# A change to a kernel

A Trainium2 kernel in raw Bass. Each change is traced through the code before it is run; then its result is given, and at the end why.

## The inputs

From the reference program:

~~~python
D_MODEL = 1024
BATCH = 1
SEQ = 256
DEPTH = 2
DEC_BATCH = 8
DEC_SEQ = 1
PAST_LEN = 2048
PAGE_SIZE = 128
N_EVEN = (DEPTH + 1) // 2
N_ODD = DEPTH // 2
MIX_A = D_MODEL // 2
MIX_B = D_MODEL - MIX_A
HG_HEAD_DIM = 128
HG_HEADS = MIX_A // HG_HEAD_DIM
GDN_HEAD_DIM = 128
GDN_HEADS = MIX_B // GDN_HEAD_DIM
GDN_CONV = 4
POOL_WINDOWS = (2, 4, 8, 16)
POOL_GROUPS = len(POOL_WINDOWS)
POOL_GROUP_DIM = D_MODEL // POOL_GROUPS
POOL_BUF = max(POOL_WINDOWS) - 1
D_FF = ((8 * D_MODEL // 3 + 127) // 128) * 128
IN_EVEN = 4 * MIX_A + 4 * MIX_B + 2 * GDN_HEADS
HG_CHUNK = 32
GDN_CHUNK = 64
EPS = 1e-6
kernel_name = 'hybrid_hgrn2_gdn_pool_decoder_step'
~~~

The reference program's inputs, by name, type and shape:

~~~text
x_prompt: float32 [1, 256, 1024]
x_sample: float32 [8, 1, 1024]
state_hgrn: float32 [1, 8, 4, 128, 128]
state_gdn: float32 [1, 8, 4, 128, 128]
state_gdn_conv: float32 [1, 8, 3, 1536]
state_pool: float32 [1, 8, 15, 1024]
hgrn_lb: float32 [1, 512]
w_in_even: float32 [1, 1024, 4104]
hgrn_norm_w: float32 [1, 128]
gdn_conv_w: float32 [1, 4, 1536]
gdn_a_log: float32 [1, 4]
gdn_dt_bias: float32 [1, 4]
gdn_norm_w: float32 [1, 128]
w_out_even: float32 [1, 1024, 1024]
pool_w_in: float32 [1, 1024, 1024]
pool_w_group: float32 [1, 4, 256, 256]
pool_scale: float32 [1, 1024]
norm_ffn1: float32 [2, 1024]
ffn1_w_gate: float32 [2, 1024, 2816]
ffn1_w_up: float32 [2, 1024, 2816]
ffn1_w_down: float32 [2, 2816, 1024]
norm_mix: float32 [2, 1024]
norm_ffn2: float32 [2, 1024]
ffn2_w_gate: float32 [2, 1024, 2816]
ffn2_w_up: float32 [2, 1024, 2816]
ffn2_w_down: float32 [2, 2816, 1024]
final_norm: float32 [1024]
~~~

## The kernel

This version passes the check below. Parts that the changes do not touch are left out, as marked.

~~~python
from contextlib import ExitStack
import numpy as np
import concourse.bass as bass
from concourse import mybir
F32 = mybir.dt.float32
F32R = mybir.dt.float32r
BF16 = mybir.dt.bfloat16
U16 = mybir.dt.uint16
ALU = mybir.AluOpType
ACT = mybir.ActivationFunctionType
P = 128
EPS = 1e-6
PROMPT, NSAMP = 256, 8
TOK = PROMPT + NSAMP
CH = PROMPT // P
D, DFF = 1024, 2816
KD, KF = D // P, DFF // P
BLK = 256
NB = DFF // BLK
# ... lines 20 to 22 left out
CT = 3 * MIX // P
WINDOWS = (2, 4, 8, 16)
PBUF = max(WINDOWS) - 1
PAD = PBUF + 1
# ... lines 27 to 31 left out
READ = {1: 4, 2: 5, 4: 6, 5: 7}
# ... lines 33 to 39 left out
S_FFN = [0, FFN_SLOTS + 40, 2 * FFN_SLOTS + 40, 3 * FFN_SLOTS + 48]
# ... lines 41 to 46 left out
def build(nc, A, O_):
# ... lines 48 to 50 left out
    (y_prompt, y_sample, hg_p, gdn_p, conv_p, pool_p, hg_s, gdn_s, conv_s, pool_s) = O_
    FFN_W = [(f1g[0], f1u[0], f1d[0]), (f2g[0], f2u[0], f2d[0]),
             (f1g[1], f1u[1], f1d[1]), (f2g[1], f2u[1], f2d[1])]
    FFN_NORM = [0, 2, 3, 5]
    ctx = ExitStack()
    with ctx:
        def sb(name, shape, dt=F32, on=None):
            return (on or ctx).enter_context(nc.sbuf_tensor(name, shape, dt))
# ... lines 59 to 63 left out
        x = sb("x", [P, KD, TOK])
        hn = sb("hn", [P, KD, TOK])
        rstd = sb("rstd", [P, TOK])
        ident = sb("ident", [P, P])
        mean_w = sb("mean_w", [P, P])
        ones = sb("ones", [P, P])
        upper = sb("upper", [P, P])
        strict = sb("strict", [P, P])
# ... lines 72 to 77 stand in the diff
        with ExitStack() as ffn_space:
            x_hi = sb("x_hi", [P, KD, TOK], F32R, ffn_space)
            x_lo = sb("x_lo", [P, KD, TOK], F32R, ffn_space)
            a_hi = sb("a_hi", [P, KF, TOK], F32R, ffn_space)
# ... lines 82 to 84 left out
        XH = sb("XH", [P, KD * TOK])
        XL = sb("XL", [P, KD * TOK])
        HS1, HS2, TOTS = XL[:, 0:512], XL[:, 512:1024], XL[:, 1024:2048]
        PT = sb("PT", [P, 32, TOK])
        C = sb("C", [P, CT, TOK])
        O = sb("O", [P, KD, TOK])
        DEC = sb("DEC", [P, 8, P])
        AT = sb("AT", [P, 8, P])
        with ExitStack() as xw_space:
            xw_hi = sb("xw_hi", [P, KD, TOK], F32R, xw_space)
            xw_lo = sb("xw_lo", [P, KD, TOK], F32R, xw_space)
# ... lines 96 to 103 left out
        VN = sb("VN", [P, 8, P])
# ... lines 105 to 110 left out
        PTf = PT[:, :, :].rearrange("p a b -> p (a b)")
        QP, KS = PTf[:, 16 * TOK:16 * TOK + 1024], PTf[:, 16 * TOK + 1024:16 * TOK + 2048]
        ATT = PTf[:, 16 * TOK + 2048:16 * TOK + 3072].rearrange("p (i n) -> p i n", n=P)
        HVT = PTf[:, 0:1024].rearrange("p (i n) -> p i n", n=P)
        HKT = PTf[:, 1024:2048].rearrange("p (i n) -> p i n", n=P)
        GG = sb("GG", [P, 4, TOK])
        SBUFS = sb("SBUFS", [P, 2, NSAMP, P])
# ... lines 118 to 131 left out
        VM = sb("VM", [96, NSAMP, P], F32R)
        fold = sb("fold", [96, 32])
        headm = sb("headm", [96, HEADS])
        diagm = sb("diagm", [96, NSAMP])
        WV = sb("WV", [P, 5, 32])
        CB = sb("CB", [P, CT, 24])
        SMALL = sb("SMALL", [P, 384])
        cnt = sb("cnt", [P, 4, 16])
        rinv = sb("rinv", [P, 3])
# ... lines 141 to 143 left out
        ps = ctx.enter_context(nc.psum_tensor("ps", [P, 8, 512], F32))
# ... lines 145 to 151 left out
        (hi_done, lo_done, used, silu_done, prod_done, ahi_done, alo_done, res_done,
         x_done, sq_done, ss_done, root_done, rstd_done, xwhi_done, xwlo_done,
         gate_done, sg_done, p_ready, const_done,
         par_in, x_T, pooled, dve_chain, act_chain, pool_chain) = [sem(n) for n in (
             "hi_done", "lo_done", "used", "silu_done", "prod_done", "ahi_done",
             "alo_done", "res_done", "x_done", "sq_done", "ss_done", "root_done", "rstd_done",
             "xwhi_done", "xwlo_done", "gate_done", "sg_done", "p_ready", "const_done", "par_in",
             "x_T", "pooled", "dve_chain",
             "act_chain", "pool_chain")]
        stage_sem = {}
        def st(name):
            if name not in stage_sem:
# ... lines 164 to 169 stand in the diff
        rstd2 = rstd[:, :].unsqueeze(1).broadcast_to([P, 2, TOK])
        def group_w(half):
            return (DEC, AT)[half][:, :, :].rearrange("p a b -> p (a b)").rearrange("p (a n) -> p a n", n=256)
        def tile_of(n, z):
# ... lines 174 to 183 left out
        def mixer_space_free(eng):
            eng.wait_ge(st("stored"), 16 * 3)
# ... lines 186 to 190 left out
        def _(sp):
            def load(s, src, i=None):
                if s >= RAW:
                    sp.wait_ge(lo_done, v(s - RAW + 1, i, 8))
                sp.dma_start(raw[:, s % RAW, :], src).then_inc(raw_in[s % RAW], 16)
            def cols(w, half, c0):
                return w[half * 512:(half + 1) * 512, :].rearrange("(k p) n -> p k n", p=P)[:, :, bass.ds(c0, BLK)]
            def load4(s, src, i=None):
                if s >= RAW:
                    sp.wait_ge(lo_done, v(s - RAW + 1, i, 8))
                sp.dma_start(raw[:, s % RAW, :].rearrange("p (k n) -> p k n", k=4), src)\
                    .then_inc(raw_in[s % RAW], 16)
            def ffn(n):
# ... lines 204 to 207 left out
                with sp.Fori(0, NB // 2) as i:
# ... lines 209 to 214 left out
                with sp.Fori(0, (KF - 6) // 8) as i:
                    for q in range(8):
                        load(s1 + 6 + q, wd[bass.ds(i * (8 * P) + (6 + q) * P, P), :], i)
            for c in range(2):
                sp.dma_start(PTf[:, c * D:(c + 1) * D], x_prompt[0, c * P:(c + 1) * P, :]).then_inc(st(f"x_in{c}"), 16)
            for src, r in rows[4:]:
                sp.dma_start(prow[8 * r:8 * r + 8, :], src.rearrange("(k p) -> k p", p=P)).then_inc(par_in, 16)
            ffn(0)
            for n, b in enumerate(PROJ):
                for half in range(2):
                    load4(S_PROJ + 2 * n + half, cols(w_in[0], half, b * BLK))
            for q, (n, half) in enumerate(WO):
                load4(S_WOUT + q, cols(w_out[0], half, n * BLK))
            ffn(1)
            ffn(2)
# ... lines 230 to 242 stand in the diff
                for q in range(lo, hi):
                    tick(S_PROJ + q)
            def tap0(c0):
                act.wait_ge(p_ready, c0 // 2 + 2 if c0 == 8 else (2 if c0 == 4 else 4))
                for c in range(c0, c0 + 4):
                    w = C_CONV + (CONV - 1) * CT + c
                    ins = A.activation(C[:, c, 0:PROMPT], PT[:, 16 + c, 0:PROMPT], ACT.Identity, scale=par[:, w:w + 1])
# ... lines 250 to 254 left out
            A.copy(CB[:, :, :], ps[:, 6, 0:CT * 24].rearrange("p (c r) -> p c r", c=CT)).then_inc(st("conv_hist"), 1)
# ... lines 256 to 260 left out
            link(A.activation(GB[:, 3, :], GB[:, 1, :], ACT.Exp, scale=-1.0))
# ... lines 262 to 269 left out
            A.activation(C[:, 0:8, :], C[:, 0:8, :], ACT.Silu).then_inc(st("conv_silu"), 1)
            slots(14, 15)
            act.wait_ge(st("conv_silu"), 1)
            A.activation(hn[:, :, :], C[:, 0:8, :], ACT.Square).then_inc(st("norm_sq"), 1)
            slots(15, 16)
            act.wait_ge(st("tok_T"), 1)
            A.copy(SMALL[:, 0:32], ps[:, 6, 0:32]).then_inc(st("gb_tok"), 1)
            act.wait_ge(st("gb_rows_mm"), 1)
            A.activation(SMALL[:, 96:128], ps[:, 7, 0:32], ACT.Exp)
            A.copy(SMALL[:, 128:160], ps[:, 7, 32:64]).then_inc(st("bs"), 1)
            act.wait_ge(st("cum_mm"), 2)
            A.activation(QE[:, :, :], psA[:, 4:8, :], ACT.Exp)
            A.activation(SMALL[:, 64:72], psA[:, :, P - 1], ACT.Exp).then_inc(st("ebl"), 1)
            slots(16, 18)
            act.wait_ge(st("ncum"), 1)
            A.activation(SMALL[:, 48:56], SMALL[:, 40:48], ACT.Exp, scale=-1.0).then_inc(st("ebt"), 1)
# ... lines 286 to 288 left out
            A.activation(RN[:, :], ps[:, 7, 0:TOK], ACT.Sqrt, bias=eps[:, 0:1]).then_inc(st("norm_root"), 1)
            slots(18, 22)
            act.wait_ge(st("conv"), 2)
            A.activation(C[:, 8:12, :], C[:, 8:12, :], ACT.Silu).then_inc(st("conv_silu"), 1)
# ... lines 293 to 315 left out
            A.copy(VT[:, :, :], psB).then_inc(st("tiles_copied"), 1)
# ... lines 317 to 322 left out
            A.copy(READS, ps[:, 6, :]).then_inc(st("read_rows"), 1)
# ... lines 324 to 326 left out
            A.copy(HVT, psD).then_inc(st("tiles_copied"), 1)
            act.wait_ge(st("samp_vn"), 1)
            A.copy(KVH[:, 0, :].rearrange("p (h b) -> p h b", h=4), C[:, 4:8, PROMPT:TOK])
            A.copy(KVH[:, 1, :], WV[:, 0, :]).then_inc(st("kv_hi"), 1)
# ... lines 331 to 333 left out
            for l in range(1, LEVELS):
# ... lines 335 to 337 left out
                A.copy(half_cols(Xf, l, 0), half_cols(psAf, l, 0)).then_inc(st("inv_xc"), 1)
# ... lines 339 to 346 left out
                if l == LEVELS - 1:
                    gates[1]()
                    act.wait_ge(st("gates"), 1)
                    A.activation(PT[:, 12:16, :], PT[:, 12:16, :], ACT.Identity, scale=par[:, C_HGN:C_HGN + 1])
                    A.activation(PT[:, 28:32, :], PT[:, 28:32, :], ACT.Identity, scale=par[:, C_GDN:C_GDN + 1])\
# ... lines 352 to 354 left out
                if l < LEVELS - 1:
                    act.wait_ge(st("inv_u"), l)
                    A.copy(U[:, :, :], psC).then_inc(st("inv"), 1)
            act.wait_ge(st("tiles_T"), 5)
            A.copy(HKT, psC).then_inc(st("tiles_copied"), 1)
            act.wait_ge(st("hs_mm"), 1)
            A.copy(HS1, ps[:, 2, :]).then_inc(st("hs1"), 1)
            act.wait_ge(st("s1_mm"), 1)
            A.copy(S1[:, :, :], psA[:, 0:4, :]).then_inc(st("s1"), 1)
            act.wait_ge(st("ho_mm"), 1)
            samples_stored(act, (2, 3))
            A.copy(O[:, 0:4, 0:PROMPT], psC.rearrange("p (h c) t -> p h (c t)", h=4)).then_inc(st("o_copied"), 1)
# ... lines 367 to 372 left out
            A.activation(RN[:, :], ps[:, 0, 0:TOK], ACT.Sqrt, bias=eps[:, 0:1], scale=1.0 / DH).then_inc(st("norm_root"), 1)
            act.wait_ge(st("o_mm"), 1)
            A.copy(O[:, 4:8, 0:P], psA[:, 0:4, :])
            A.copy(O[:, 4:8, P:2 * P], psA[:, 4:8, :]).then_inc(st("o_copied"), 1)
# ... lines 377 to 379 left out
            A.activation(RN2[:, :], ps[:, 6, 0:TOK], ACT.Sqrt, bias=eps[:, 0:1], scale=1.0 / DH).then_inc(st("norm_root"), 1)
            samples_stored(act, (4, 5))
            for k in range(KD):
                if k % 4 == 0:
                    act.wait_ge(st("o_norm"), 2 * (k // 4) + 2)
                A.copy(x_hi[:, k, :], O[:, k, :]).then_inc(st("o_hi"), 1)
# ... lines 386 to 390 left out
        def odd_scalar(act, tick, norm, root):
            tick(S_PIN)
            root(4)
            for q in range(1, 4):
# ... lines 395 to 403 stand in the diff
            chain = [0]
            def link(ins):
                chain[0] += 1
                ins.then_inc(act_chain, 1)
                act.wait_ge(act_chain, chain[0])
            def tick(s, i=None):
# ... lines 410 to 415 left out
                nc.scalar.copy(w_hi[:, w % SPL, :], raw[:, w % RAW, :]).then_inc(hi_done, 1)
            def square(n, z, d):
                act.wait_ge(x_done, 8 * n + z + 1)
                nc.scalar.activation(hn[:, d, :], x[:, d, :], ACT.Square).then_inc(sq_done, 1)
            def scaled(n, d):
                out = parts(n)[0][:, d, :] if n < 6 else XH[:, d * TOK:(d + 1) * TOK]
# ... lines 422 to 431 stand in the diff
            def ffn(n):
                s0, b0 = S_FFN[n], NB * n
                def silu(b, i=None):
                    act.wait_ge(gate_done, v(b + 1, i, 2))
# ... lines 436 to 438 left out
                def round_a(b, i=None):
                    act.wait_ge(prod_done, v(b + 1, i, 2))
                    f = 2 * (b - b0) if i is None else i * 4 + 2 * (b - b0)
                    nc.scalar.copy(a_hi[:, bass.ds(f, 2), :], pr[:, :, :]).then_inc(ahi_done, 1)
                def blk(b, i=None):
                    s = s0 + 4 * (b - b0)
                    tick(s, i)
                    if b > b0:
                        round_a(b - 1, i)
                    elif n:
                        root(FFN_NORM[n])
                    tick(s + 1, i)
# ... lines 451 to 456 stand in the diff
                with act.Fori(0, NB // 2) as i:
                    blk(b0 + 1, i)
                    blk(b0 + 2, i)
                s1 = s0 + 4 * NB
                tick(s1)
                round_a(b0 + NB - 1)
# ... lines 463 to 471 left out
            act.dma_start(PTf[0:NSAMP, 2 * D:3 * D], x_sample[:, 0, :]).then_inc(st("x_in2"), 16)
            for src, r in rows[:4]:
                act.dma_start(prow[8 * r:8 * r + 8, :], src.rearrange("(k p) -> k p", p=P)).then_inc(par_in, 16)
            for z in range(1, KD, 2):
                act.wait_ge(x_T, z + 1)
                nc.scalar.copy(x[:, z, :], ps[:, z, 0:TOK]).then_inc(st("x_odd"), 1)
            act.wait_ge(st("par_T"), 1)
            nc.scalar.copy(par[:, 0:C_CONV], ps[:, 0, TOK:TOK + C_CONV]).then_inc(st("par_ok"), 1)
# ... lines 480 to 482 left out
            act.wait_ge(x_done, 8)
            scaled(0, 0)
            act.wait_ge(raw_in[0], 16)
            for y in range(2):
                nc.scalar.copy(w_hi[:, 0, y * 512:(y + 1) * 512], raw[:, 0, y * 512:(y + 1) * 512])\
                    .then_inc(hi_done if y else st("hi_half"), 1)
            scaled(0, 1)
            scaled(0, 2)
            tick(1 - LEAD)
            for d in range(3, KD):
                scaled(0, d)
            tick(2 - LEAD)
            for d in range(KD):
                square(0, d, d)
            act.wait_ge(st("par_T"), 2)
            nc.scalar.copy(par[:, C_CONV:NPAR], ps[:, 4, C_CONV:NPAR]).then_inc(st("par_ok"), 1)
            ffn(0)
            even_scalar(act, tick, link, norm, root)
            mixer_space_free(act)
# ... lines 502 to 517 stand in the diff
                for q in range(lo, hi):
                    tick(S_PROJ + q)
                    if q % 2 == 0 and q > 4:
                        evac(q // 2 - 1)
            def tap(c0, j):
                back = CONV - 1 - j
                for c in range(c0, c0 + 4):
                    w = C_CONV + j * CT + c
                    ins = V.scalar_tensor_tensor(C[:, c, back:PROMPT], PT[:, 16 + c, 0:PROMPT - back],
                                                 par[:, w:w + 1], C[:, c, back:PROMPT], ALU.mult, ALU.add)
# ... lines 528 to 537 left out
            V.tensor_tensor(WAB[:, :, :], WAB[:, :, :], par[:, 8:16].unsqueeze(2).broadcast_to([P, KD, 8]), ALU.mult)\
# ... lines 539 to 546 left out
            link(V.tensor_tensor(GB[:, 7, :], ps[0:8, 7, 0:TOK], rstd[0:8, :], ALU.mult))
            V.tensor_scalar(GB[:, 0, :], GB[:, 7, :], ab8[:, 0:1], None, ALU.add).then_inc(st("gate_rows"), 1)
# ... lines 549 to 555 left out
            link(V.tensor_tensor(GB[:, 2, :], GB[:, 2, :], GB[:, 4, :], ALU.add))
# ... lines 557 to 603 left out
            V.tensor_scalar(SMALL[:, 40:48], ps[:, 6, 32:40], -1.0, None, ALU.mult).then_inc(st("ncum"), 1)
# ... lines 605 to 637 left out
            V.tensor_tensor(QE[:, :, :], QE[:, :, :], C[:, 0:4, P:2 * P], ALU.mult).then_inc(st("gdn_in"), 1)
# ... lines 639 to 642 left out
            V.tensor_tensor(hb(kq), C[:, 4:8, smp], C[:, 0:4, smp], ALU.mult).then_inc(st("samp_kq"), 1)
# ... lines 644 to 654 left out
            def kv_parts(y, keys, values):
# ... lines 656 to 663 left out
                V.tensor_tensor(hb(v3[:, 1, :]), values, hb(hi[:, 1, :]), ALU.subtract).then_inc(st("kv3"), 1)
# ... lines 665 to 692 left out
            V.tensor_tensor(WV[:, 3, :], SMALL[:, 192:224], SMALL[:, 224:256], ALU.mult).then_inc(st("samp_kq"), 1)
# ... lines 694 to 699 left out
            V.tensor_tensor(vn, tmp2, SMALL[:, 128:160], ALU.mult).then_inc(st("samp_vn"), 1)
# ... lines 701 to 704 left out
            def level_update(l):
                half = 1 << l
# ... lines 707 to 735 left out
            def new_state(j):
                dve.wait_ge(st("samp_dec"), j + 1)
                dve.wait_ge(st("samp_outer"), j + 1)
                V.tensor_tensor(SV(j), SV(j), psD, ALU.add).then_inc(st("samp_new"), 1)
# ... lines 740 to 776 left out
            V.tensor_tensor(O[:, 4:8, smp], hb(rdq), hb(WV[:, 2, :]), ALU.add).then_inc(st("so"), 1)
            V.tensor_tensor(O[:, 0:4, smp], hb(ps[:, 7, 0:32]), hb(WV[:, 4, :]), ALU.add).then_inc(st("so"), 1)
# ... lines 779 to 784 left out
            V.tensor_tensor(HS2, HS2, ps[:, 3, :], ALU.add).then_inc(st("hs2"), 1)
# ... lines 786 to 789 left out
            V.tensor_tensor(VT[:, 4:8, :], VT[:, 4:8, :], VN[:, 4:8, :], ALU.subtract).then_inc(st("rhs1"), 1)
# ... lines 791 to 794 left out
            link(V.tensor_tensor(S2[:, :, :], S1[:, :, :], SMALL[:, 68:72].unsqueeze(2).broadcast_to([P, 4, P]),
                                 ALU.mult))
            def gated(y):
# ... lines 798 to 808 left out
                for k in range(4 * y, 4 * y + 4):
                    dve.wait_ge(st("o_hi"), k + 1)
                    V.tensor_tensor(x_lo[:, k, :], O[:, k, :], x_hi[:, k, :].bitcast(F32), ALU.subtract)\
# ... lines 812 to 815 left out
            V.tensor_tensor(S2[:, :, :], S2[:, :, :], psB[:, 4:8, :], ALU.add).then_inc(st("s2"), 1)
# ... lines 817 to 829 left out
        def odd_vector(dve, tick, link, residual, root_inverse):
            V = nc.vector
            W = PAD + TOK
            up = PTf[:, 0:KD * W].rearrange("p (k t) -> p k t", k=KD)
            wa = PTf[:, KD * W:2 * KD * W].rearrange("p (k t) -> p k t", k=KD)
            wb = PTf[:, 2 * KD * W:3 * KD * W].rearrange("p (k t) -> p k t", k=KD)
            dve.wait_ge(x_done, 8 * 5)
            tick(S_PIN)
            root_inverse(4)
# ... lines 839 to 845 stand in the diff
                dve.wait_ge(used, S_PIN + 2 * m + 2)
                z = (2 * m + 2) % 8
                V.tensor_tensor(up[:, pair, PAD:], ps[:, z:z + 2, 0:TOK], rstd2, ALU.mult).then_inc(st("pool_u"), 1)
                dve.wait_ge(st("pool_u"), m + 1)
                if m < 3:
                    tick(S_PIN + 2 * m + 2)
                src, dst = up, wa
                for step in range(gi + 1):
                    back = 1 << step
                    lo = 2 * back - 1
                    link(V.tensor_tensor(dst[:, pair, lo:end], src[:, pair, lo:end], src[:, pair, lo - back:end - back],
                                         ALU.add))
                    src, dst = dst, (wb if dst is wa else wa)
                win = src[:, pair, PAD:PAD + PROMPT]
                u = up[:, pair, PAD:PAD + PROMPT]
                out = hn[:, pair, :]
                V.scalar_tensor_tensor(out[:, :, 16:PROMPT], win[:, :, 16:], 1.0 / w, u[:, :, 16:], ALU.mult,
                                       ALU.subtract)
                us = up[:, pair, PAD + PROMPT:]
                hs = SMALL[:, 64 + 16 * gi:80 + 16 * gi].rearrange("p (k b) -> p k b", k=2)
# ... lines 866 to 874 stand in the diff
            residual(par[:, C_SCALE:C_SCALE + 8], lambda d: (st("group_done"), GROUPS.index(d // 2) + 1), 5)
        @block.vector
        def _(dve):
            chain = [0]
            def link(ins):
                chain[0] += 1
                ins.then_inc(dve_chain, 1)
                dve.wait_ge(dve_chain, chain[0])
            def tick(s, i=None):
# ... lines 884 to 887 left out
                nc.vector.tensor_tensor(w_lo[:, w % SPL, :], raw[:, w % RAW, :],
                                        w_hi[:, w % SPL, :].bitcast(F32), ALU.subtract).then_inc(lo_done, 1)
            def residual(scale, ended, n=None, tiles=range(KD)):
                for z in tiles:
                    d = tile_of(n, z)
                    dve.wait_ge(*ended(d))
                    sc = scale if isinstance(scale, float) else scale[:, d:d + 1]
                    nc.vector.scalar_tensor_tensor(x[:, d, :], ps[:, (z + 2) % 8 if n == 5 else d, 0:TOK], sc, x[:, d, :], ALU.mult, ALU.add)\
                        .then_inc(x_done, 1)
                    if n is not None and n < 6 and z > tiles[0]:
                        weighted(n, z - 1)
                if n is not None and n < 6:
                    weighted(n, tiles[-1])
            def weighted(n, z):
# ... lines 902 to 904 left out
                nc.vector.scalar_tensor_tensor(lo[:, d, :], x[:, d, :], par[:, 8 * n + d:8 * n + d + 1],
                                               hi[:, d, :].bitcast(F32), ALU.mult, ALU.subtract)\
                    .then_inc(xwlo_done, 1)
            def root_inverse(n):
                dve.wait_ge(root_done, n + 1)
                nc.vector.reciprocal(rstd[:, :], rstd[:, :]).then_inc(rstd_done, 1)
                dve.wait_ge(rstd_done, n + 1)
            def ffn(n):
                s0, b0 = S_FFN[n], NB * n
                def gate(b, i=None):
                    dve.wait_ge(used, v(s0 + 4 * (b - b0) + 2, i, 8))
                    if b > b0:
                        dve.wait_ge(alo_done, v(b, i, 2))
                    st4 = 4 * ((b - b0 + (n == 3)) % 2)
# ... lines 919 to 923 left out
                def prod(b, i=None):
                    dve.wait_ge(sg_done, v(b + 1, i, 2))
                    dve.wait_ge(used, v(s0 + 4 * (b - b0) + 4, i, 8))
# ... lines 927 to 959 left out
                dve.wait_ge(alo_done, b0 + NB)
# ... lines 961 to 965 left out
                residual(0.5, lambda d: (res_done, 7 * n + d + 1) if d < KD - 1 else (used, s1 + KF), FFN_NORM[n] + 1)
                tick(s1 + KF - 1)
            nc.vector.memset(mean_w[:, :], 1.0 / D).then_inc(const_done, 1)
            nc.vector.memset(eps[:, :], EPS)
            nc.vector.memset(ones[:, :], 1.0).then_inc(const_done, 1)
            dve.wait_ge(st("consts"), 1)
            link(nc.vector.tensor_tensor(fold[:, :], ident[0:96, 0:32], ident[0:96, 32:64], ALU.add))
            link(nc.vector.tensor_tensor(fold[:, :], fold[:, :], ident[0:96, 64:96], ALU.add))
            f3 = fold[:, :].rearrange("p (h b) -> p h b", h=4)
            nc.vector.tensor_tensor(headm[:, :], f3[:, :, 0], f3[:, :, 1], ALU.add)
            link(nc.vector.tensor_tensor(diagm[:, :], f3[:, 0, :], f3[:, 1, :], ALU.add))
            for b in range(2, NSAMP):
                if b < 4:
                    nc.vector.tensor_tensor(diagm[:, :], diagm[:, :], f3[:, b, :], ALU.add)
                ins = nc.vector.tensor_tensor(headm[:, :], headm[:, :], f3[:, :, b], ALU.add)
                if b < NSAMP - 1:
                    link(ins)
            for gi, w in enumerate(WINDOWS):
                link(nc.vector.memset(cnt[:, gi, :], 1.0 / w))
                for t in range(w - 1):
                    ins = nc.vector.memset(cnt[:, gi, t:t + 1], 1.0 / (t + 1))
                link(ins)
            for z in range(0, KD, 2):
                dve.wait_ge(x_T, z + 1)
                nc.vector.tensor_copy(x[:, z, :], ps[:, z, 0:TOK]).then_inc(x_done, 2)
            dve.wait_ge(x_done, 8)
            dve.wait_ge(st("par_ok"), 1)
            weighted(0, 0)
            for y in range(2):
                dve.wait_ge(*((hi_done, 1) if y else (st("hi_half"), 1)))
                nc.vector.tensor_tensor(w_lo[:, 0, y * 512:(y + 1) * 512], raw[:, 0, y * 512:(y + 1) * 512],
                                        w_hi[:, 0, y * 512:(y + 1) * 512].bitcast(F32), ALU.subtract)\
# ... lines 998 to 1001 left out
            for d in range(3, KD):
                weighted(0, d)
            tick(2 - LEAD)
            ffn(0)
            even_vector(dve, tick, link, residual, weighted, root_inverse)
            mixer_space_free(dve)
# ... lines 1008 to 1022 stand in the diff
            for q in range(2):
                blk_slot(S_PROJ + 2 + q, q, 0)
            def slots(lo, hi):
                for q in range(lo, hi):
# ... lines 1027 to 1035 left out
            for c in range(CT):
                ins = tr(ps[:, 6, c * 24:(c + 1) * 24], ROWS2[0:24, c * P:(c + 1) * P], ident[0:24, 0:24])
            ins.then_inc(st("conv_hist_T"), 1)
            pe.wait_ge(st("wab"), 1)
            for k in range(KD):
                ins = mm(ps[0:8, 7, 0:TOK], WAB[:, k, :], x[:, k, :], start=k == 0, stop=k == KD - 1)
# ... lines 1042 to 1045 left out
            for c in range(CT):
                ins = tr(ps[0:11, 4 + c // 4, c % 4 * P:(c % 4 + 1) * P], PT[:, 16 + c, PROMPT - 3:TOK], ident[:, :])
# ... lines 1048 to 1052 left out
            for c in range(2):
                for y, row in ((0, 5), (1, 6)):
                    ins = tr(ps[:, 6, 16 * c + 8 * y:16 * c + 8 * y + 8], GB[:, row, c * P:(c + 1) * P], ident[0:8, 0:8])
            ins.then_inc(st("tok_T"), 1)
            pe.wait_ge(st("gate_rows"), 3)
            mm(ps[:, 7, 0:64], ones[0:8, :], SMALL[0:8, 256:320], start=True, stop=True).then_inc(st("gb_rows_mm"), 1)
            slots(16, 17)
            pe.wait_ge(st("gb_tok"), 1)
            gt = SMALL[:, 0:32].rearrange("p (c y j) -> p c y j", c=2, y=2)
            mm(ps[:, 6, 32:40].rearrange("p (c h) -> p c h", c=2), upper[:, :], gt[:, :, 0, 0:4], start=True,
               stop=True).then_inc(st("cum_mm"), 1)
            for i, (c, h) in enumerate(ch):
                ins = mm(psA[:, i, :], gt[:, c, 0, h:h + 1].broadcast_to([P, P]), upper[:, :], start=True, stop=True)
# ... lines 1066 to 1249 left out
            for h in range(4):
                mm(psA[:, h, :], VN[:, h, :], DEC[:, h, :], start=True, stop=True)
            for h in range(4):
                mm(psA[:, 4 + h, :], S1[:, h, :], QE[:, h, :], start=True, stop=False)
                ins = mm(psA[:, 4 + h, :], VN[:, 4 + h, :], DEC[:, 4 + h, :], start=False, stop=True)
            ins.then_inc(st("o_mm"), 1)
            pe.wait_ge(st("so"), 2)
            for h in range(4):
                ins = mm(psB[:, 4 + h, :], KT[:, 4 + h, :], VN[:, 4 + h, :], start=True, stop=True)
# ... lines 1259 to 1262 left out
            for q, (n, half) in enumerate(WO):
# ... lines 1264 to 1269 left out
                for k4 in range(4):
                    k = 4 * half + k4
                    pe.wait_ge(st("o_lo"), k + 1)
                    for j in range(2):
                        ins = three(ps[:, 2 * n + j, 0:TOK], s, k4 * BLK + j * P, x_hi[:, k, :], x_lo[:, k, :],
                                    k == 0, k == KD - 1)
                ins.then_inc(used, 1)
        def odd_tensor(pe, mm, three, first_slots, xw_slot):
            tr = nc.tensor.transpose
            W = PAD + TOK
            up = PTf[:, 0:KD * W].rearrange("p (k t) -> p k t", k=KD)
# ... lines 1281 to 1283 left out
            for d in range(KD):
# ... lines 1285 to 1287 left out
            for q in range(2, 8):
                banks = (2 * (q // 2) + 2) % 8
                if banks == sum_bank(4) and q % 2 == 0:
                    pe.wait_ge(root_done, 5)
                    pe.wait_ge(st("hist_sums"), 1)
                elif q % 2 == 0:
                    pe.wait_ge(x_done, 8 * 4 + banks + 2)
# ... lines 1295 to 1313 stand in the diff
            def three(out, s, c0, hi, lo, first, last):
                wh = w_hi[:, s % SPL, c0:c0 + P]
                wl = w_lo[:, s % SPL, c0:c0 + P]
                mm(out, wh, hi, start=first, stop=False)
                mm(out, wh, lo, start=False, stop=False)
                return mm(out, wl, hi, start=False, stop=last)
            def blk_slot(s, half, banks, i=None, k_wait=None, hi=x_hi, lo=x_lo, order=range(KD)):
                pe.wait_ge(lo_done, v(s + 1, i, 8))
                for k in order[4 * half:4 * half + 4]:
# ... lines 1323 to 1329 left out
            def xw_slot(s, half, banks, n=None, i=None):
                order = ORDER5 if n == 5 else range(KD)
                blk_slot(s, half, banks, i, n is not None and (lambda k: (xwlo_done, 8 * n + order.index(k) + 1)),
                         *parts(n), order)
            def norm(n):
                alone = POOLED[n] < KD
                if alone:
                    pe.wait_ge(sq_done, 8 * n + KD)
                    mm(ps[:, sum_bank(n), 0:TOK], mean_w[:, :], hn[:, KD - 1, :], start=True, stop=False)
# ... lines 1339 to 1341 left out
            def first_slots(s, banks, n):
                pe.wait_ge(x_done, 8 * n + (4 if n == 5 else banks + 2))
# ... lines 1344 to 1346 left out
            def opening(banks):
# ... lines 1348 to 1358 left out
                nc.tensor.transpose(ps[:, 4, 0:NPAR], prow[0:NPAR, :], ident[0:NPAR, 0:NPAR]).then_inc(st("par_T"), 1)
# ... lines 1360 to 1362 left out
            def ffn(n):
                s0, b0, nn = S_FFN[n], NB * n, FFN_NORM[n]
                def blk(b, i=None):
                    s = s0 + 4 * (b - b0)
                    banks = 4 * ((b - b0 + (n == 3)) % 2)
                    if b:
                        pe.wait_ge(silu_done, v(b, i, 2))
                    if b == b0:
# ... lines 1371 to 1376 left out
                    if b == b0:
                        pe.wait_ge(x_done, 8 * nn + 8)
                    xw_slot(s + 2, 0, banks + 2, nn if b == b0 and nn == 5 else None, i)
                    xw_slot(s + 3, 1, banks + 2, nn if b == b0 and nn == 5 else None, i)
                if n:
                    blk(b0)
                else:
# ... lines 1384 to 1389 stand in the diff
                s1 = s0 + 4 * NB
                def down(f, ds, i=None):
                    hi, lo = (a_hi[:, f, :], a_lo[:, f, :]) if i is None else \
                        [a[:, bass.ds(i * 8 + f, 1), :].rearrange("p a t -> p (a t)") for a in (a_hi, a_lo)]
# ... lines 1394 to 1397 left out
                pe.wait_ge(alo_done, b0 + NB - 1)
# ... lines 1399 to 1401 left out
                pe.wait_ge(prod_done, b0 + NB)
# ... lines 1403 to 1412 left out
                pe.wait_ge(alo_done, b0 + NB)
                for d in range(KD):
                    ins = down(KF - 2, [d])
                    if d == KD - 1:
                        ins.then_inc(used, 1)
                    down(KF - 1, [d]).then_inc(res_done if d < KD - 1 else used, 1)
# ... lines 1419 to 1422 left out
            for c in (2, 0, 1):
                n = P if c < CH else NSAMP
                pe.wait_ge(st(f"x_in{c}"), 16)
                for d in range(KD):
                    ins = nc.tensor.transpose(ps[:, d, c * P:c * P + n],
                                              PTf[0:n, c * D + d * P:c * D + (d + 1) * P], ident[0:n, 0:n])
# ... lines 1429 to 1431 left out
            pe.wait_ge(x_done, 2)
            nc.tensor.transpose(ps[:, 0, TOK:TOK + C_CONV], prow[0:C_CONV, :], ident[0:C_CONV, 0:C_CONV])\
                .then_inc(st("par_T"), 1)
            pe.wait_ge(const_done, 2)
            pe.wait_ge(x_done, 6)
# ... lines 1437 to 1451 left out
            pe.wait_ge(x_done, 8 * 6 + 7)
# ... lines 1453 to 1457 left out
            pe.wait_ge(x_done, 8 * 7)
            back(0, 1).then_inc(st("y_T"), 1)
# ... lines 1460 to 1464 left out
            for c in range(1, 3):
                back(c, 1).then_inc(st("y_T"), 1)
        @block.gpsimd
        def _(pool):
            G = nc.gpsimd
            n_chain = [0]
            def link(ins):
                n_chain[0] += 1
                ins.then_inc(pool_chain, 1)
                pool.wait_ge(pool_chain, n_chain[0])
# ... lines 1475 to 1479 left out
            pool.dma_start(prow[C_HGN:C_HGN + 1, :], hgn).then_inc(st("conv_par_in"), 16)
            pool.dma_start(prow[C_GDN:C_GDN + 1, :], gdn_n).then_inc(st("conv_par_in"), 16)
# ... lines 1482 to 1486 left out
            def sum_squares(n):
                acc = hn[:, tile_of(n, 0), :]
                pool.wait_ge(sq_done, 8 * n + 1)
                for z in range(1, POOLED[n]):
                    pool.wait_ge(sq_done, 8 * n + z + 1)
                    ins = G.tensor_tensor(acc, acc, hn[:, tile_of(n, z), :], ALU.add)
                    if z < POOLED[n] - 1:
                        link(ins)
                ins.then_inc(pooled, 1)
# ... lines 1496 to 1530 left out
            def store(dst, src):
                outs[0] += 16
                pool.dma_start(dst, src).then_inc(st("stored"), 16)
            store(conv_s[0, :, 0:CONV - 2, :], state_conv[0, :, 1:CONV - 1, :])
            store(pool_s[0, :, 0:PBUF - 1, :], state_pool[0, :, 1:PBUF, :])
            sum_squares(1)
            pool.wait_ge(x_done, 8 * 2)
# ... lines 1538 to 1571 left out
            store(gdn_p[0, 0].rearrange("h k v -> k h v"), S2[:, :, :])
            sum_squares(2)
            sum_squares(3)
            for half in range(2):
                pool.dma_start(group_w(half), pool_grp[0, 2 * half:2 * half + 2]
                               .rearrange("g (k p) n -> p (g k) n", p=P)).then_inc(st("grp_in"), 16)
            samples_stored(pool, (0, 1))
# ... lines 1579 to 1589 stand in the diff
        "hgrn_norm_w", "gdn_conv_w", "gdn_a_log", "gdn_dt_bias", "gdn_norm_w", "w_out_even", "pool_w_in",
        "pool_w_group", "pool_scale", "norm_ffn1", "ffn1_w_gate", "ffn1_w_up", "ffn1_w_down", "norm_mix",
        "norm_ffn2", "ffn2_w_gate", "ffn2_w_up", "ffn2_w_down", "final_norm"]
_OUTS = [(1, PROMPT, D), (NSAMP, 1, D), (1, 1, HEADS, DH, DH), (1, 1, HEADS, DH, DH), (1, 1, CONV - 1, 3 * MIX),
         (1, 1, PBUF, D), (1, NSAMP, HEADS, DH, DH), (1, NSAMP, HEADS, DH, DH), (1, NSAMP, CONV - 1, 3 * MIX),
         (1, NSAMP, PBUF, D)]
# ... lines 1596 to 1599 left out
    arrays, ins, outs = {}, [], []
# ... lines 1601 to 1609 left out
~~~

## The check

Each version is built for the chip and then run in the instruction-level simulator with its race detector on. The run must end, and the outputs must be finite and agree with the reference within bounds. A version can fail by a data race, a semaphore race, a deadlock, NaN or inf, wrong values, a read of memory that it has not written, or a refusal by the build. The simulator fills memory that was never written with NaN and refuses most reads of bytes that still belong to an earlier tile.

## Change 1, to the kernel above

~~~diff
--- before.py
+++ after.py
@@ -72,6 +72,7 @@
         lvl = sb("lvl", [P, 2 * LEVELS + 1, P], BF16)
         par = sb("par", [P, NPAR])
         eps = sb("eps", [P, 1])
+        seed = sb("seed", [P, 1])
         WAB = sb("WAB", [P, KD, 8])
         SEL = sb("SEL", [P, 4, NSAMP])
         ab8 = sb("ab8", [8, 8])
@@ -164,6 +165,7 @@
                 stage_sem[name] = sem(name)
             return stage_sem[name]
         prow = PTf[:, 3 * D:3 * D + P]
+        PROW = VN[:, 0:2, :].rearrange("p i n -> p (i n)")
         rows = [(n_ffn1[0], 0), (n_mix[0], 1), (n_ffn2[0], 2), (n_ffn1[1], 3), (n_mix[1], 4), (n_ffn2[1], 5),
                 (n_fin, 6), (pool_scale[0], 7)]
         block = ctx.enter_context(nc.Block())
@@ -230,13 +232,16 @@
             for q in range(8):
                 load4(S_PIN + q, cols(pool_in[0], q % 2, (3 - q // 2) * BLK))
             ffn(3)
-            for c in range(3):
-                sp.wait_ge(st(f"y_ok{c % 2}"), c // 2 + 1)
-                if c < CH:
-                    sp.dma_start(y_prompt[0, c * P:(c + 1) * P, :], PTf[:, c * D:(c + 1) * D]).then_inc(st("y_out"), 16)
-                else:
-                    sp.dma_start(y_sample[:, 0, :], PTf[0:NSAMP, c * D:(c + 1) * D]).then_inc(st("y_out"), 16)
-            sp.wait_ge(st("y_out"), 16 * 3)
+            for half in range(2):
+                cols_y = slice(half * 512, (half + 1) * 512)
+                for c in range(CH):
+                    sp.wait_ge(st(f"y_ok{c}"), half + 1)
+                    sp.dma_start(y_prompt[0, c * P:(c + 1) * P, cols_y], PTf[:, c * D + half * 512:c * D + half * 512 + 512])\
+                        .then_inc(st("y_out"), 16)
+            for c in range(2):
+                sp.wait_ge(st(f"y_ok{c}"), 3)
+            sp.dma_start(y_sample[:, 0, :], PTf[0:NSAMP, 2 * D:3 * D]).then_inc(st("y_out"), 16)
+            sp.wait_ge(st("y_out"), 16 * 5)
         def even_scalar(act, tick, link, norm, root):
             A = nc.scalar
             def slots(lo, hi):
@@ -395,9 +400,6 @@
                 tick(S_PIN + q)
             for q in range(4, 8):
                 tick(S_PIN + q)
-            act.wait_ge(st("prow_T"), 1)
-            nc.scalar.copy(C[0:23, 0:4, 0:256], ps[0:23, 0:2, :].rearrange("p b (i n) -> p (b i) n", n=256))\
-                .then_inc(st("prow"), 1)
             norm(5)
         @block.scalar
         def _(act):
@@ -422,10 +424,17 @@
                 nc.scalar.activation(out, x[:, d, :], ACT.Identity,
                                      scale=par[:, 8 * n + d:8 * n + d + 1]).then_inc(xwhi_done, 1)
             def norm(n, tiles=range(KD)):
+                if tiles[0] == 0:
+                    nc.scalar.activation(seed[:, :], eps[:, 0:1], ACT.Sqrt)
                 for z in tiles:
                     d = tile_of(n, z)
-                    square(n, z, d)
-                    scaled(n, d)
+                    if n == 6:
+                        square(n, z, d)
+                        scaled(n, d)
+                    else:
+                        act.wait_ge(x_done, 8 * n + z + 1)
+                        scaled(n, d)
+                        square(n, z, d)
             def root(n):
                 act.wait_ge(ss_done, n + 1)
                 nc.scalar.activation(rstd[:, :], ps[:, sum_bank(n), 0:TOK], ACT.Sqrt, bias=eps[:, 0:1]).then_inc(root_done, 1)
@@ -451,6 +460,9 @@
                     if b == 0:
                         root(FFN_NORM[n])
                     tick(s + 2, i)
+                    if (n, b) == (3, b0):
+                        act.wait_ge(st("prow_T"), 1)
+                        nc.scalar.copy(PROW, ps[:, 3, 0:256]).then_inc(st("prow"), 1)
                     silu(b, i)
                     tick(s + 3, i)
                 blk(b0)
@@ -502,16 +514,15 @@
             ffn(1)
             ffn(2)
             odd_scalar(act, tick, norm, root)
-            act.wait_ge(st("stored"), 16 * 5)
             ffn(3)
             root(6)
             act.wait_ge(rstd_done, 7)
-            for c in (0, 2):
-                n = P if c < CH else NSAMP
-                act.wait_ge(st("y_T"), c + 1)
-                nc.scalar.activation(PTf[0:n, c * D:(c + 1) * D].rearrange("p (a b) -> p a b", a=2),
-                                     ps[0:n, 2 + 2 * c:4 + 2 * c, :], ACT.Identity, scale=rinv[0:n, c:c + 1])\
-                    .then_inc(st(f"y_ok{c % 2}"), 1)
+            act.wait_ge(st("y_T"), 1)
+            for half in range(2):
+                nc.scalar.activation(PTf[:, half * 512:(half + 1) * 512], ps[:, 2 + half, :], ACT.Identity,
+                                     scale=rinv[:, 0:1]).then_inc(st("y_ok0"), 1)
+            nc.scalar.activation(PTf[0:NSAMP, 2 * D:2 * D + 512], ps[0:NSAMP, 6, :], ACT.Identity,
+                                 scale=rinv[0:NSAMP, 2:3]).then_inc(st("y_ok0"), 1)
         def even_vector(dve, tick, link, residual, weighted, root_inverse):
             V = nc.vector
             def slots(lo, hi):
@@ -839,7 +850,8 @@
             link(V.memset(up[:, :, 0:PAD], 0.0))
             tick(S_PIN + 1)
             dve.wait_ge(st("pool_hist"), 1)
-            V.tensor_copy(SMALL[:, 64:128], ps[:, 1, 0:64]).then_inc(st("hist_sums"), 1)
+            V.tensor_tensor(SMALL[:, 64:128].rearrange("p (g n) -> p g n", g=4), ps[:, 1, 0:64].rearrange("p (g n) -> p g n", g=4),
+                            cnt[:, :, 15:16].broadcast_to([P, 4, 16]), ALU.mult).then_inc(st("hist_sums"), 1)
             end = PAD + PROMPT
             for m, gi in enumerate(GROUPS):
                 pair, w = slice(2 * gi, 2 * gi + 2), WINDOWS[gi]
@@ -866,9 +878,8 @@
                 V.tensor_tensor(out[:, :, 0:16], win[:, :, 0:16],
                                 cnt[:, gi, :].unsqueeze(1).broadcast_to([P, 2, 16]), ALU.mult)
                 dve.wait_ge(st("hist_sums"), 1)
-                link(V.tensor_tensor(hs, hs, us, ALU.add))
-                V.tensor_tensor(out[:, :, 0:16], out[:, :, 0:16], u[:, :, 0:16], ALU.subtract)
-                V.scalar_tensor_tensor(out[:, :, PROMPT:TOK], hs, 1.0 / w, us, ALU.mult, ALU.subtract)\
+                link(V.scalar_tensor_tensor(out[:, :, PROMPT:TOK], us, 1.0 / w - 1.0, hs, ALU.mult, ALU.add))
+                V.tensor_tensor(out[:, :, 0:16], out[:, :, 0:16], u[:, :, 0:16], ALU.subtract)\
                     .then_inc(st("pool_d"), 1)
                 if m < 3:
                     tick(S_PIN + 2 * m + 3)
@@ -1008,15 +1019,18 @@
             ffn(1)
             ffn(2)
             odd_vector(dve, tick, link, residual, root_inverse)
-            dve.wait_ge(st("stored"), 16 * 5)
             ffn(3)
             dve.wait_ge(st("root_T"), 1)
             nc.vector.reciprocal(rinv[:, 0:2], ps[:, 1, 0:2])
             nc.vector.reciprocal(rinv[0:NSAMP, 2:3], ps[0:NSAMP, 1, 2:3]).then_inc(rstd_done, 1)
             dve.wait_ge(rstd_done, 7)
             dve.wait_ge(st("y_T"), 2)
-            nc.vector.tensor_scalar(PTf[:, D:2 * D].rearrange("p (a b) -> p a b", a=2), ps[:, 4:6, :], rinv[:, 1:2],
-                                    None, ALU.mult).then_inc(st("y_ok1"), 1)
+            for half in range(2):
+                nc.vector.tensor_scalar(PTf[:, D + half * 512:D + (half + 1) * 512], ps[:, 4 + half, :], rinv[:, 1:2],
+                                        None, ALU.mult).then_inc(st("y_ok1"), 1)
+            dve.wait_ge(st("y_T"), 3)
+            nc.vector.tensor_scalar(PTf[0:NSAMP, 2 * D + 512:3 * D], ps[0:NSAMP, 7, :], rinv[0:NSAMP, 2:3], None,
+                                    ALU.mult).then_inc(st("y_ok1"), 1)
         def even_tensor(pe, mm, three, blk_slot, first_slots, xw_slot):
             tr = nc.tensor.transpose
             first_slots(S_PROJ, 2, 1)
@@ -1295,19 +1309,18 @@
                 xw_slot(S_PIN + q, q % 2, banks)
             pe.wait_ge(st("grp_in"), 32)
             for m, g in enumerate(GROUPS):
-                if m == 3:
-                    pe.wait_ge(st("pool_u"), 4)
-                    for d in range(KD):
-                        ins = tr(ps[0:23, d // 4, d % 4 * P:(d % 4 + 1) * P], up[:, d, PAD + PROMPT - PBUF:PAD + TOK],
-                                 ident[:, :])
-                    ins.then_inc(st("prow_T"), 1)
-                    pe.wait_ge(st("prow"), 1)
                 pe.wait_ge(st("pool_d"), m + 1)
                 for j in range(2):
                     for kk in range(2):
                         w = group_w(g // 2)[:, 2 * (g % 2) + kk, j * P:(j + 1) * P]
                         ins = mm(ps[:, (2 * m + 2) % 8 + j, 0:TOK], w, hn[:, 2 * g + kk, :], start=kk == 0, stop=kk == 1)
                 ins.then_inc(st("group_done"), 1)
+            pe.wait_ge(x_done, 8 * 5 + 2)
+            for y in range(2):
+                for j in range(4):
+                    ins = mm(ps[32 * j:32 * j + 23, 3, y * P:(y + 1) * P], up[:, 2 * j + y, PAD + PROMPT - PBUF:PAD + TOK],
+                             ident[:, :], start=True, stop=True)
+            ins.then_inc(st("prow_T"), 1)
         @block.tensor
         def _(pe):
             mm = nc.tensor.matmul
@@ -1384,6 +1397,8 @@
                     opening(0)
                     pe.wait_ge(st("par_ok"), 2)
                 pe.wait_ge(root_done, nn + 1)
+                if n == 3:
+                    pe.wait_ge(st("prow"), 1)
                 with pe.Fori(0, NB // 2) as i:
                     blk(b0 + 1, i)
                     blk(b0 + 2, i)
@@ -1579,11 +1594,11 @@
             pool.dma_start(PBUFR[0:NSAMP * PBUF, 0:D], state_pool[0].rearrange("b r n -> (b r) n"))\
                 .then_inc(st("pbuf_in"), 16)
             sum_squares(4)
+            sum_squares(5)
             pool.wait_ge(st("prow"), 1)
-            prows = C[:, 0:4, 0:256]
-            store(pool_p[0, 0].rearrange("t (a n) -> t a n", a=4), prows[0:PBUF])
-            store(pool_s[0, :, PBUF - 1, :].rearrange("t (a n) -> t a n", a=4), prows[PBUF:PBUF + NSAMP])
-            sum_squares(5)
+            for j in range(4):
+                store(pool_p[0, 0, :, 256 * j:256 * j + 256], PROW[32 * j:32 * j + PBUF, :])
+                store(pool_s[0, :, PBUF - 1, 256 * j:256 * j + 256], PROW[32 * j + PBUF:32 * j + PBUF + NSAMP, :])
             sum_squares(6)
             pool.wait_ge(st("stored"), outs[0])
 _INS = ["x_prompt", "x_sample", "state_hgrn", "state_gdn", "state_gdn_conv", "state_pool", "w_in_even",
~~~

### Trace

1. Inventory, in diff order.
   - `seed` [P,1] is added, along with the view `PROW = VN[:, 0:2, :]`.
   - SP stores y in halves, five DMAs on `y_out`.
   - ACT loses its copy into C in `odd_scalar`. `norm` gains a Sqrt into `seed` and swaps `scaled` and `square` except for n = 6.
   - ACT's ffn(3) copies bank 3 into PROW and raises `prow`.
   - ACT and DVE lose `stored` 80, and their final evacuations are split by half.
   - DVE scales the history sums by `cnt` and rewrites the sample difference.
   - PE moves the pool-row transposes to bank 3 after the group loop and waits for `prow` before its ffn(3) loop.
   - Pool does `sum_squares(5)` first, then eight PROW stores.

2. `seed`. The source is `eps`, which DVE sets before the `ones` memset that carries the second `const_done`. PE waits `const_done` 2 before its sums, and ACT's first root follows `ss_done`. The first `norm` comes after root(0) inside ffn(0), so `eps` is ordered. Nothing reads `seed`; its repeated writers are all ACT. Growth is 4 bytes of data per partition.

3. Norm order. Could `scaled` now write before x is ready or before its old bytes are free? The added `act.wait_ge(x_done, 8 * n + z + 1)` is the same threshold that `square` holds. At z = 0, n = 5 it is 41; at z = 3, 44; at z = 7, 48. Only an ACT Square stood between before, and it supplied no further wait. `xwhi_done` and `sq_done` still rise once per tile in tile order. Closed.

4. History sums. `cnt[:, gi, 15]` must be 1/w. The overwritten entries are t < w-1: only 0 for w = 2, and 0..14 for w = 16, so entry 15 stays 1/w in every group. The broadcast is [P,4,16] against 64 sums, and `hs` reads 64+16*gi, the same grouping. The old result is (h+u)/w-u; the new one is u*(1/w-1)+h/w, which is equal. Shapes are [P,2,8] throughout. The new scalar_tensor_tensor is linked, and `pool_d` now rides on the last tensor_tensor, later on DVE's queue. All three pieces of `out` precede that increment. The earlier `out[:, :, 0:16]` multiply stands before the link, whose completion wait covers it in queue order.

5. Pool-row matmuls. Is bank 3 free? Residual 5 reads bank (z+2)%8: z = 0 gives 2, z = 1 gives 3, z = 7 gives 1. `x_done` 42 means banks 2 and 3 are read out. All `pool_u` increments precede this on DVE, so the dropped `pool_u` 4 wait is covered.
   - Source columns run from 16+256-15 = 257 to 280, giving 23.
   - Each output is [23,128] at partition 0, 32, 64 or 96. The TensorE page allows column tiles at those starts, and K is the full 128.
   - j = 0, y = 0 takes tile 0; j = 1, y = 1 takes tile 3 at columns 128..255; j = 3, y = 1 takes tile 7. DRAM column 256j+128y matches tile 2j+y.
   - The y = 1 start clears bits, not data, so the y = 0 columns survive.

6. Does ACT read unwritten PSUM? It copies all 128 partitions, including rows 23..31 of each quadrant. The group matmul at m = 0, j = 1 wrote bank 3, columns 0:264, over all 128 partitions, so the bytes are written and finite. The stores take 32j..32j+14 and 32j+15..32j+22 only.

7. Bank 3 after that. For n = 3 and b = b0, banks = 4*((0+1)%2) = 4, so PE fills 4..7. The next block has banks 0 and reaches bank 3. PE's `pe.wait_ge(st("prow"), 1)` stands before that loop, so the ACT read is finished. `sum_bank(5)` is left out, so its distance from bank 3 is not shown.

8. Deadlock around `prow`? ACT reaches the copy after root(5) and tick(s+2). `prow_T` needs DVE's second residual tile and the completed group loop. PE issues `prow_T` before ffn(3), and root(5) needs `ss_done`, fed by Pool's sum, now ahead of Pool's `prow` wait. That reordering keeps the cycle open: sum 5, root 5, copy, `prow`, PE loop. The first gate needs only slots s and s+1, and neither waits for `prow`.

9. Overlay. PT lies over FFN storage. When is `up` overwritten? ACT's silu and round_a come after its `prow_T` wait. DVE's gate waits for `used` of PE slots issued after the row matmuls; the TensorE page states matmuls complete in program order. Closed.

10. PROW bytes. XH, XL, PT, C, O, DEC and AT take 8448+8448+33792+12672+8448+4096+4096 = 80000 bytes before the space holding VN. The visible FFN arrays are 16896+23232 bytes, with three lines left out. An a_lo like a_hi brings it to 63360, leaving room for small gate buffers. Whether VN shares bytes with a live `xw` array at norm 5 depends on left-out lines; no printed line shows a clash. The removed `stored` 80 wait covered five stores: three by `mixer_space_free` at 48, plus the two from C that no longer exist.

11. Final stores. ACT raises `y_ok0` to 1, 2, 3, and DVE raises `y_ok1` to 1, 2, 3. SP waits 1,1 then 2,2 then 3,3. Five DMAs give 80, matching `16 * 5`. Pool's stores add to `outs[0]`, so its last wait scales.

12. ACT reads bank 6 after only `y_T` 1. Is it written? `y_T` 1 rides on `back(0, 1)`, and the later printed loop issues only `back(1, 1)` and `back(2, 1)`. The half-0 calls have their place in lines 1453 to 1457, between the wait for seven tiles and the wait for eight. With the half-0 transpose of c = 2 there, in-order PE completion covers bank 6. Those lines are left out. DVE waits `y_T` 2 for banks 4 and 5 and `y_T` 3 for bank 7, while ACT's bank 6 is separate. `rinv[:, 2:3]` is covered by `rstd_done` 7.

13. Weighing. No printed line yields a failure. The riskiest access is the bank 6 read after `y_T` 1, closed by PE order if the half-0 transposes sit before `back(0, 1).then_inc(st("y_T"), 1)`. Next is the choice of VN for PROW. The forecast is a pass, with a data race as the main alternative.

Verdict before the run: it passes the check (chance of passing: 77 in 100).

### Result

The version passed the check. It also gave the right result on a Trainium2 chip.

## Why change 1 passed

A near version failed with a data race:

~~~text
RaceCondition: Single-core race (core 0)
WRITE(rstd) without proper synchronization with prior op READ(rstd) which is DVE instruction #712, but this WRITE is only synchronized with DVE instructions through #711.
Prior Instruction I-3420 : DVE TensorTensor wait:S[used]>=242 out=[dt.float32@PT_set+1136:[[8448, 128], [280, 2], [1, 264]]] in=[dt.float32@ps_set+2048:[[4096, 128], [512, 2], [1, 264]], dt.float32@rstd_set:[[264, 128], [0, 2], [1, 264]]] op=AluOpType.mult  update:S[pool_u]++1
Current Instruction I-1969 : ACT Activation out=[dt.float32@rstd_set:[[264, 1], [1, 1]]] in=[dt.float32@eps_set:[[1, 1], [1, 1]], 0, 1, 0] func=ActivationFunctionType.Sqrt 
~~~

From that version to this one (the hunks that bear on the fault; 4 others are left out):

~~~diff
--- before.py
+++ after.py
@@ -73,4 +73,5 @@
         par = sb("par", [P, NPAR])
         eps = sb("eps", [P, 1])
+        seed = sb("seed", [P, 1])
         WAB = sb("WAB", [P, KD, 8])
         SEL = sb("SEL", [P, 4, NSAMP])
@@ -425,5 +426,5 @@
             def norm(n, tiles=range(KD)):
                 if tiles[0] == 0:
-                    nc.scalar.activation(rstd[0:1, 0:1], eps[0:1, 0:1], ACT.Sqrt)
+                    nc.scalar.activation(seed[:, :], eps[:, 0:1], ACT.Sqrt)
                 for z in tiles:
                     d = tile_of(n, z)
~~~

The easiest place to break was the new first line of `norm`, an ACT Sqrt issued before any `x_done` wait. The near version wrote it to `rstd[0:1, 0:1]`. The message pairs that write (I-1969) with a DVE read of `rstd` (I-3420). The read's output offset 1136 is 4*280+16, so `gi` is 2. Its input offset 2048 is bank 4, so `m` is 1, and it is the multiply by `rstd2` that raises `pool_u`. ACT was ordered only through DVE instruction #711, and the read is #712. The Sqrt belongs to `norm(5)` by position (inferred). No printed wait before it on ACT covers this multiply (`tick` is left out, but the message puts the ordering at #711), while the `x_done` wait comes only afterwards.

The passing version writes `seed[:, :]` from `eps[:, 0:1]`. No printed line reads `seed`, and all its writers are ACT, so no other engine's access can meet the write. The real overwrite of `rstd` stays in `root`, behind `act.wait_ge(ss_done, n + 1)`. That sum needs the x tiles of `residual`, which DVE issues after all four multiplies.

The deciding rule comes from the message: a write must be ordered after another engine's earlier read of the same bytes. Whether the near version would go wrong on a chip is not run.

The trace in hindsight. The forecast was right. Step 2 decided it: `seed` has no reader and only ACT writers, which is what separates this version from the near one. Step 10 rested on left-out lines for `VN` against `xw_hi` and `xw_lo`, and inferred its five stores from the constants 48 and 80. Step 12 placed the half-0 transposes in left-out lines. The simulator pass settles that neither place raised an error or a wrong value there. The chip run gave a right result but proves no ordering by itself. Step 2 did not say what the same Sqrt would have met in `rstd`.

To carry over. When an extra activation is issued early on one engine, ahead of that engine's waits, check every other engine's reads of its destination. A scratch tile that only the issuing engine writes and nobody reads has none.
